# A change to a kernel

A Trainium2 kernel in raw Bass. Each change is traced through the code before it is run; then its result is given, and at the end why.

## The inputs

From the reference program:

~~~python
D_MODEL = 1024
BATCH = 1
SEQ = 2048
DEPTH = 1
DEC_BATCH = 1
DEC_SEQ = 32
PAST_LEN = 1024
CHUNK = 64
D_MIX = D_MODEL
ML_HEADS = 4
ML_DIM = 128
ML_WIDTH = ML_HEADS * ML_DIM
SB_HEADS = 8
SB_DIM = 64
SB_WIDTH = SB_HEADS * SB_DIM
Q_BLOCK = 128
D_FF = 2816
CONV_W = 3
EPS = 1e-6
SPLIT_SIZES = (ML_WIDTH, ML_WIDTH, ML_WIDTH, ML_WIDTH, ML_HEADS, ML_HEADS, SB_WIDTH, SB_WIDTH, SB_WIDTH)
D_IN = 4 * ML_WIDTH + 2 * ML_HEADS + 3 * SB_WIDTH
kernel_name = "hymba_mlstm_stickbreaking_convffn_step"
_drawn_inputs = setup_inputs
def setup_inputs(seed: int = 0) -> dict:
    key = jax.random.key(seed)
    ks = jax.random.split(key, 32)
    nrm = lambda k, shape: jax.random.normal(k, shape, jnp.float32)
    return {
        "x_prompt": nrm(ks[0], (BATCH, SEQ, D_MODEL)),
        "x_sample": nrm(ks[1], (DEC_BATCH, DEC_SEQ, D_MODEL)),
        "c_prompt": nrm(ks[2], (BATCH, D_MODEL)),
        "c_sample": nrm(ks[3], (DEC_BATCH, D_MODEL)),
        "state_mlstm_c": 0.1 * nrm(ks[4], (DEPTH, DEC_BATCH, ML_HEADS, ML_DIM, ML_DIM)),
        "state_mlstm_n": 0.5 * nrm(ks[5], (DEPTH, DEC_BATCH, ML_HEADS, ML_DIM)),
        "state_mlstm_m": 0.5 * nrm(ks[6], (DEPTH, DEC_BATCH, ML_HEADS)),
        "cache_sb_k": nrm(ks[7], (DEPTH, DEC_BATCH, PAST_LEN, SB_HEADS, SB_DIM)),
        "cache_sb_v": nrm(ks[8], (DEPTH, DEC_BATCH, PAST_LEN, SB_HEADS, SB_DIM)),
        "state_ffn_conv": nrm(ks[9], (DEPTH, DEC_BATCH, CONV_W - 1, 2 * D_FF)),
        "w_ada": 0.5 * D_MODEL ** -0.5 * nrm(ks[10], (DEPTH, D_MODEL, 6 * D_MODEL)),
        "b_ada": 0.01 * nrm(ks[11], (DEPTH, 6 * D_MODEL)),
        "norm1_w": 1.0 + 0.02 * nrm(ks[12], (DEPTH, D_MODEL)),
        "w_in": D_MODEL ** -0.5 * nrm(ks[13], (DEPTH, D_MODEL, D_IN)),
        "b_ig": 0.1 * nrm(ks[14], (DEPTH, ML_HEADS)),
        "b_fg": 3.0 + 0.5 * nrm(ks[15], (DEPTH, ML_HEADS)),
        "ml_norm_w": 1.0 + 0.02 * nrm(ks[16], (DEPTH, ML_HEADS, ML_DIM)),
        "sb_q_norm_w": 1.0 + 0.02 * nrm(ks[17], (DEPTH, SB_DIM)),
        "sb_k_norm_w": 1.0 + 0.02 * nrm(ks[18], (DEPTH, SB_DIM)),
        "sb_out_norm_w": 1.0 + 0.02 * nrm(ks[19], (DEPTH, SB_WIDTH)),
        "w_out": D_MIX ** -0.5 * nrm(ks[20], (DEPTH, D_MIX, D_MODEL)),
        "norm2_w": 1.0 + 0.02 * nrm(ks[21], (DEPTH, D_MODEL)),
        "w_up": D_MODEL ** -0.5 * nrm(ks[22], (DEPTH, D_MODEL, 2 * D_FF)),
        "w_conv": CONV_W ** -0.5 * nrm(ks[23], (DEPTH, CONV_W, 2 * D_FF)),
        "b_conv": 0.01 * nrm(ks[24], (DEPTH, 2 * D_FF)),
        "w_down": D_FF ** -0.5 * nrm(ks[25], (DEPTH, D_FF, D_MODEL)),
    }
def setup_inputs(seed=0):
    import zlib
    import numpy as np
    out = dict(_drawn_inputs(seed))
    spreads = {}
    factors = {'cache_sb_k': 4.362,
     'b_fg': 2.693,
     'ml_norm_w': 8.0,
     'sb_q_norm_w': 8.0,
     'sb_k_norm_w': 2.823,
     'sb_out_norm_w': 8.0,
     'norm2_w': 2.784,
     'b_conv': 8.0}
    for name, (base, spread) in spreads.items():
        noise = np.random.default_rng([zlib.crc32(name.encode()), seed]).standard_normal(out[name].shape)
        drawn = base * np.exp(spread * noise) if base else spread * noise
        out[name] = __import__('jax').numpy.asarray(drawn.astype(out[name].dtype))
    for name, factor in factors.items():
        out[name] = (out[name] * factor).astype(out[name].dtype)
    return out
~~~

## The kernel

This version passes the check below. Parts that the changes do not touch are left out, as marked.

~~~python
from contextlib import ExitStack
import itertools
import numpy as np
import concourse.bass as bass
from concourse import mybir
F32 = mybir.dt.float32
F32R = mybir.dt.float32r
ACT = mybir.ActivationFunctionType
ALU = mybir.AluOpType
AX = mybir.AxisListType
P = 128
D = 1024
KD = D // P
SEQ, DEC, PAST = 2048, 32, 1024
NPT = SEQ // P
NT = NPT + 1
TOK = NT * P
MH, MD = 4, 128
SH, SD = 8, 64
W5 = 512
# ... lines 21 to 25 left out
NMOD = 2 * KD
# ... lines 27 to 33 left out
def at_least(eng, sem, value):
    if not (isinstance(value, int) and value <= 0):
        eng.wait_ge(sem, value)
def tok(t):
    return bass.ds(t * P, P)
class Kernel:
# ... lines 40 to 42 left out
    def sem(self, name):
        self.nsem += 1
        self.own.append(self.nc.alloc_semaphore(f"{name}_{self.nsem}"))
        return self.own[-1]
# ... lines 47 to 50 left out
    def sems(self, *names):
        return [self.sem(n) for n in names]
    def scratch(self, name, shape, dt=F32):
        self.d[name] = self.nc.dram_tensor(name, shape, dt, kind="Internal").ap()
        return self.d[name]
def sbuf(nc, ctx, name, shape, dt=F32):
    return ctx.enter_context(nc.sbuf_tensor(name, shape, dt))
def psum(nc, ctx, name, shape):
    return ctx.enter_context(nc.psum_tensor(name, shape, F32))
# ... lines 60 to 66 left out
def turns_of_four(eng, body):
    for t in range(4):
        body(Turn(t, t, 0))
    with eng.Fori(1, NPT // 4 - 1) as q:
        for j in range(4):
# ... lines 72 to 78 stand in the diff
    for dst, which, flip in ((K[:, b], 1, 0), (Q[:, b, 0], 0, 0), (Q[:, b, 1], 0, 1)):
        for half in range(2):
            yield dst[half * SD:(half + 1) * SD], d["qk_T"][which, half ^ flip, h, :, 0:SEQ]
def front(k, c, gc, dec, Q, K):
# ... lines 83 to 88 left out
    NR, NW, NS, NB, NX = 2, 12, 3, 4, 3
    AHEAD = NW - KD
    BY_ACT = 4
    HN = MH * NT
    last = NT - 1
    spans = [(n * W5, W5) for n in range(SEQ // W5)] + [(SEQ, P)]
    thirds = ((0, 172), (172, 342), (342, W5))
    c_in = k.sem("c_loaded")
# ... lines 97 to 103 stand in the diff
    raw_in = [k.sem(f"w_raw_loaded{n}") for n in range(NR)]
    w_low_dve = k.sem("w_low_by_dve")
    w_high, w_low, w_used, summed, taken = k.sems("w_high", "w_low", "w_used", "projected", "psum_taken")
    stored = [k.sem(f"proj_stored{n}") for n in range(NS)]
# ... lines 108 to 110 left out
    turn_stored = [k.sem("turn_stored0"), k.sem("turn_stored1")]
    sample_copied, sample_joined = k.sems("sample_copied", "sample_joined")
    first_in = k.sem("first_head_loaded")
    wg_high, wg_low, gates_summed, gates_taken, pad_stored = k.sems(
        "wg_high", "wg_low", "gates_summed", "gates_taken", "pad_stored")
    gates_stored = [k.sem(f"gates_stored{n}") for n in range(3)]
# ... lines 117 to 123 left out
    with ExitStack() as s:
        with ExitStack() as early:
            h_plain = [sbuf(nc, early, f"h1_plain{n}", [P, KD, TOK]) for n in range(2)]
# ... lines 127 to 153 stand in the diff
        block = s.enter_context(nc.Block())
        ada = h_plain[1][:, :, 0:4 * W5]
        bias, rows = h_plain[0][0:2, 0, 0:4 * W5], h_plain[0][0:2, 1, 0:4 * W5]
        x = lambda t: xs[:, t % NX]
        junk = xs[:, NX]
        xT = lambda t: R[:, 2 * (t % 2):2 * (t % 2) + 2].rearrange("p b n -> p (b n)")
        which = lambda t: slice(int(t == NPT), int(t == NPT) + 1)
        h_raw = lambda t: h_plain[1][:, :, tok(t)]
# ... lines 162 to 165 left out
        grow = lambda n: turnbuf[0:HN, n // 4, n % 4 * P:(n % 4 + 1) * P].bitcast(F32)
        IG, FG, AB, LF, B, RUN, M, U, G, W0, W1, W2 = (grow(n) for n in range(12))
        init, cut_b = ends[:, 0], ends[:, 1]
        end_a, end_b, end_m, before = (row[0:1, 0:HN].rearrange("o (h n) -> o h n", n=NT) for row in (FG, AB, LF, W1))
# ... lines 170 to 173 left out
        def weight(q, part):
            slot = q % NW
            return ring[:, slot, part] if slot < KD else late[:, slot - KD, part]
# ... lines 177 to 184 left out
        def _(sp):
            def load_x(t):
                at_least(sp, x_turned, t - NX + 1)
                sp.dma_start(x(t), d["x_all"][tok(t), :]).then_inc(x_in[t % NX], 16)
            def load_w(q):
                g, kk = divmod(q, KD)
                if q >= NR:
                    low_ready(sp, q - NR)
                sp.dma_start(raw[:, q % NR], d["w_in7"][ORDER[g], kk * P:(kk + 1) * P, :]).then_inc(raw_in[q % NR], 16)
            def store(n):
# ... lines 195 to 199 left out
                sp.dma_start(d["proj_out"][ORDER[g], tok(t), :], stage[:, n % NS]).then_inc(stored[n % NS], 16)
            def load_first_head():
# ... lines 202 to 205 left out
                for q in range(NQ - NR, NQ):
                    low_ready(sp, q)
                for n, (dst, src) in enumerate(head_parts(d, Q, K, 0)):
# ... lines 209 to 222 stand in the diff
                store(t)
                if t == last - 2:
                    for q in range(KD + NR, NW):
                        load_w(q)
            for q in range(NW, 2 * KD):
                load_w(q)
            for g in range(1, NG):
                for t in range(NT):
                    if t % 2 == 0 and t // 2 < AHEAD + NR and g + 1 < NG:
                        load_w((g + 1) * KD + t // 2)
                    if t == last and g + 1 < NG:
                        for kk in range(AHEAD + NR, KD):
                            load_w((g + 1) * KD + kk)
# ... lines 236 to 242 left out
        def _(act):
            copy = lambda to, at: nc.scalar.activation(to, at, ACT.Copy)
            def spread(t):
                act.wait_ge(x_in[t % NX], 16 * (t // NX) + 16)
                at_least(act, x_scaled, t - NX + 1)
                nc.scalar.activation(junk, x(t), ACT.Square, accum_out=st[:, t % NX, 0:1]).then_inc(squared, 1)
                act.wait_ge(squared, t + 1)
                nc.scalar.activation(st[:, t % NX, 1:2], st[:, t % NX, 0:1], ACT.Sqrt, bias=c["eps"][:],
                                     scale=1.0 / D).then_inc(std1_ready, 1)
            def split(q):
                act.wait_ge(raw_in[q % NR], 16 * (q // NR) + 16)
# ... lines 254 to 261 left out
                copy(weight(q, 0), raw[:, q % NR]).then_inc(w_high, 1)
            def shift(t):
# ... lines 264 to 271 left out
                copy(hH[:, :, tok(t)], h_raw(t)).then_inc(h_high, 1)
            def take(n):
# ... lines 274 to 284 left out
                copy(stage[:, n % NS], acc[:, n % NB]).then_inc(sample_copied, 1)
# ... lines 286 to 292 left out
            def take_turned(m):
# ... lines 294 to 297 left out
                copy(qH(m), pT).then_inc(turn_taken, 1)
# ... lines 299 to 312 left out
            act.dma_start(bias, d["b_ada"][:, 0:4 * W5].to_broadcast([2, 4 * W5])).then_inc(small_in, 16)
            act.dma_start(n1[:], d["norm1_T"]).then_inc(small_in, 16)
            act.dma_start(c["norm2"][:], d["norm2_T"]).then_inc(small_in, 16)
            act.dma_start(wg[:], d["w_gate"].rearrange("(k p) n -> p k n", p=P)).then_inc(small_in, 16)
# ... lines 317 to 331 stand in the diff
                        split(q)
                take(t)
                if t + 2 < NT:
                    shift(t + 2)
                if t + 4 < NT:
                    spread(t + 4)
            for q in range(NW, 2 * KD):
                split(q)
            for g in range(1, NG):
                for t in range(NT):
# ... lines 342 to 345 left out
                    if t == last and g + 1 < NG:
# ... lines 347 to 358 left out
        def _(dve):
            v = nc.vector
            def scale_rows(t):
                dve.wait_ge(std1_ready, t + 1)
                v.reciprocal(st[:, t % NX, 2:3], st[:, t % NX, 1:2]).then_inc(rstd1_ready, 1)
                dve.wait_ge(rstd1_ready, t + 1)
                v.tensor_scalar(x(t), x(t), st[:, t % NX, 2:3], None, ALU.mult).then_inc(x_scaled, 1)
# ... lines 366 to 371 left out
            def gate_log():
# ... lines 373 to 381 left out
                v.scalar_tensor_tensor(out=LF, in0=FG, scalar=0.0, in1=AB, op0=ALU.min, op1=ALU.subtract).then_inc(lf_ready, 1)
# ... lines 383 to 385 left out
            def gate_ends():
                dve.wait_ge(ends_turned, 1)
                v.tensor_copy(flat(end_a), R[0:1, 0, 0:HN]).then_inc(ends_taken, 1)
                v.tensor_copy(flat(end_b), R[0:1, 0, P:P + HN]).then_inc(ends_taken, 1)
# ... lines 390 to 403 left out
            def gate_rows():
                dve.wait_ge(before_turned, 1)
                v.tensor_copy(gcol[:, 0:1], R[0:HN, 1, 0:1]).then_inc(before_taken, 1)
                dve.wait_ge(before_taken, 1)
                v.scalar_tensor_tensor(out=M, in0=B, scalar=gcol[:, 0:1], in1=RUN, op0=ALU.add, op1=ALU.max).then_inc(m_ready, 1)
                v.tensor_tensor(G, IG, B, ALU.subtract).then_inc(u_ready, 1)
                dve.wait_ge(m_ready, 1)
                v.tensor_tensor(U, B, M, ALU.subtract).then_inc(u_ready, 1)
                dve.wait_ge(u_ready, 2)
                v.tensor_copy(gcol[:, 1:2], U[:, P - 1:P]).then_inc(dl_ready, 1)
            def gate_columns():
                dve.wait_ge(w_ready, 3)
                v.tensor_scalar(dd[:], c["ident"][0:HN, 0:HN], W0[:, P - 1:P], -1.0, ALU.mult, ALU.mult).then_inc(diag_ready, 1)
                dve.wait_ge(w_turned, 1)
                for q in range(3):
                    src = R[:, 2, q * P:q * P + HN].rearrange("p (h n) -> p n h", h=MH)
                    v.tensor_copy(gc[:, :, q, :], src).then_inc(cols_taken, 1)
                dve.wait_ge(dec_summed, 1)
                v.tensor_copy(dec[:], R[:, 3, 0:HN].rearrange("p (h n) -> p n h", h=MH)).then_inc(cols_taken, 1)
            def turned_low(m):
                dve.wait_ge(turn_taken, m + 1)
                at_least(dve, low_stored, 16 * m)
                v.tensor_tensor(qL, pT, qH(m).bitcast(F32), ALU.subtract).then_inc(turn_low, 1)
            def split_lows(g):
                for q in range((g + 1) * KD, (g + 2) * KD):
                    if by_dve(q):
                        dve.wait_ge(w_high, q + 1)
                        v.tensor_tensor(weight(q, 1), raw[:, q % NR], weight(q, 0).bitcast(F32), ALU.subtract).then_inc(w_low_dve, 1)
            def join_sample(g):
# ... lines 433 to 437 left out
                v.tensor_tensor(at, at, acc[DEC:2 * DEC, n % NB], ALU.add).then_inc(taken if ORDER[g] != 4 else sample_joined, 1)
            def norm(m):
# ... lines 440 to 442 left out
                part = stage[:, n % NS]
                heads = part.rearrange("p (h e) -> p h e", e=SD)
                dve.wait_ge(taken, n + 1)
                v.tensor_tensor(sq[:, m % 2], part, part, ALU.mult).then_inc(squares, 1)
                dve.wait_ge(squares, m + 1)
                v.tensor_reduce(nst[:, m % 2, 0], sq[:, m % 2].rearrange("p (h e) -> p h e", e=SD), AX.X,
                                ALU.add).then_inc(reduced, 1)
                dve.wait_ge(std_ready, m + 1)
                v.reciprocal(nst[:, m % 2, 2], nst[:, m % 2, 1]).then_inc(rstd_ready, 1)
                dve.wait_ge(rstd_ready, m + 1)
                v.tensor_tensor(heads, heads, nst[:, m % 2, 2].unsqueeze(2).to_broadcast([P, SH, SD]),
                                ALU.mult).then_inc(scaled, 1)
                dve.wait_ge(scaled, m + 1)
                g = m // NT
# ... lines 457 to 467 stand in the diff
                for e, (a, b) in enumerate(thirds):
                    at = slice(n * W5 + a, n * W5 + b)
                    op = v.tensor_tensor(rows[:, at], acc[32 * e:32 * e + 2, n, a:b], bias[:, at], ALU.add)
                op.then_inc(rows_ready, 1)
            dve.wait_ge(mod_turned, 1)
            v.tensor_copy(c["mod"][:, 0:NMOD], acc[:, 0, 0:2 * NMOD].rearrange("p (j c) -> p j c", c=2)).then_inc(mod_ready, 1)
            dve.wait_ge(mod_ready, 1)
            v.tensor_scalar(c["A1"][:], c["mod"][:, KD:2 * KD, :], 1.0, None, ALU.add).then_inc(lead, 1)
            dve.wait_ge(lead, 1)
            v.tensor_tensor(c["A1"][:], c["A1"][:], n1[:].unsqueeze(2).to_broadcast([P, KD, 2]), ALU.mult).then_inc(scale1, 1)
# ... lines 478 to 483 stand in the diff
                if t + 3 < NT:
                    scale_rows(t + 3)
            join_sample(0)
            for n, (a, w) in enumerate(spans):
# ... lines 488 to 510 left out
        def _(pool):
            g_ = nc.gpsimd
            def split_low(q):
                pool.wait_ge(w_high, q + 1)
                g_.tensor_tensor(weight(q, 1), raw[:, q % NR], weight(q, 0).bitcast(F32), ALU.subtract).then_inc(w_low, 1)
            def low(t):
                pool.wait_ge(h_high, t + 1)
                to = hL[:, :, tok(t)] if t < NPT else hH[:, :, SEQ + DEC:SEQ + 2 * DEC]
                own = tok(t) if t < NPT else slice(SEQ, SEQ + DEC)
                g_.tensor_tensor(to, h_plain[1][:, :, own], hH[:, :, own].bitcast(F32), ALU.subtract).then_inc(h_low, 1)
# ... lines 521 to 598 left out
        def _(pe):
            mm_, turn_ = nc.tensor.matmul, nc.tensor.transpose
# ... lines 601 to 604 left out
                for kk in range(KD):
                    op = turn_(xT(t)[:, kk * P:(kk + 1) * P], x(t)[:, kk * P:(kk + 1) * P], c["ident"][:])
                op.then_inc(x_turned, 1)
# ... lines 608 to 615 stand in the diff
                    op.then_inc(mod_summed, 1)
                pe.wait_ge(rows_ready, 4)
                for j in range(NMOD):
                    op = turn_(acc[:, 0, 2 * j:2 * j + 2], rows[:, j * P:(j + 1) * P], c["ident"][0:2, 0:2])
                op.then_inc(mod_turned, 1)
            def project(n):
# ... lines 622 to 637 stand in the diff
                pe.wait_ge(wg_low, 1)
                pe.wait_ge(dve_part, NT)
                pe.wait_ge(act_part, NT)
                for n, (a, w) in enumerate(spans):
                    at_least(pe, gates_taken, 2 * n - 6)
                    w = min(w, SEQ + DEC - a)
                    low, at = (hL, a) if a < SEQ else (hH, a + DEC)
                    for kk in range(KD):
                        at_k = kk // 4 * 64 + kk % 4 * 8
                        both = wgHL[:].rearrange("p a b n -> p (a b n)")[:, at_k:at_k + 40]
                        mm_(R[0:40, n % 4, 0:w], both, hH[:, kk, a:a + w], start=(kk == 0), stop=False,
                            skip_group_check=True)
                        op = mm_(R[0:8, n % 4, 0:w], both[:, 0:8], low[:, kk, at:at + w], start=False, stop=(kk == KD - 1),
                                 skip_group_check=True)
                    op.then_inc(gates_summed, 1)
            def turn_ends():
                pe.wait_ge(run_ready, 2)
                turn_(R[0:1, 0, 0:HN], RUN[:, P - 1:P], c["ident"][0:HN, 0:HN])
                turn_(R[0:1, 0, P:P + HN], B[:, P - 1:P], c["ident"][0:HN, 0:HN]).then_inc(ends_turned, 1)
            def turn_before():
                pe.wait_ge(before_ready, 2)
                turn_(R[0:HN, 1, 0:1], flat(before), c["ident"][0:1, 0:1]).then_inc(before_turned, 1)
            def turn_weights():
# ... lines 661 to 665 left out
                mm_(R[:, 3, 0:HN], c["nones"][0:HN, :], dd[:], start=True, stop=True).then_inc(dec_summed, 1)
# ... lines 667 to 694 left out
def attention(k, c, Q, K, rows0, LG0, RU0):
    nc, d = k.nc, k.d
    W4, NPB1 = 4, NPB + 1
    PROMPT, SAMPLE, KEYS, QUERIES = range(4)
# ... lines 699 to 731 left out
    before = lambda h: sum(items[n][0] == SAMPLE or items[n][1] < h for n in scored if items[n][0] != SAMPLE or h > 3)
    NZ, NX, RB, RS, RA, RC, RO = 3, 2, 4, 8, 8, 4, 4
    qk_in = [k.sem("qk_loaded0"), k.sem("qk_loaded1")]
    rest_in = k.sem("later_keys_loaded")
    v_in = [k.sem("v_loaded0"), k.sem("v_loaded1")]
# ... lines 737 to 741 left out
    taken = [k.sem("turned_taken_by_act"), k.sem("turned_taken_by_dve")]
    stored = [k.sem(f"o_stored{n}") for n in range(RO)]
    rows0_set, rows0_in = k.sems("first_rows_set", "first_rows_loaded")
    with ExitStack() as s:
        S = sbuf(nc, s, "aS", [P, RS, W5])
        C = sbuf(nc, s, "aC", [P, RC, SEQ + 1])
        A = sbuf(nc, s, "aA", [P, RA, W5])
        of = sbuf(nc, s, "aof", [P, RO, 2 * SD])
        OT = sbuf(nc, s, "aOT", [P, 2, 2 * P])
        xq = sbuf(nc, s, "bxq", [P, W5])
        xk = sbuf(nc, s, "bxk", [P, NPB1, W5])
# ... lines 753 to 758 stand in the diff
        sbuf(nc, s, "ak_place", [P, 2 * SEQ])
        halves = sbuf(nc, s, "ahalves", [P, SD])
# ... lines 761 to 763 left out
        X = psum(nc, s, "a_x", [P, NX, W5])
# ... lines 765 to 776 left out
        def last(n):
# ... lines 778 to 791 left out
        def part(ring, depth, n):
# ... lines 793 to 805 left out
        def _(sp):
            def load(h):
                if h == 0:
                    load_values(h)
                    rest = slice(2 * W5, SEQ)
                    for dst, src in itertools.islice(head_parts(d, Q, K, 0), 2):
                        sp.dma_start(dst[:, rest].bitcast(F32), src[:, rest]).then_inc(rest_in, 16)
                else:
                    at_least(sp, z_ready, before(h - 1))
                    for dst, src in head_parts(d, Q, K, h):
                        sp.dma_start(dst.bitcast(F32), src).then_inc(qk_in[h % 2], 16)
# ... lines 817 to 822 left out
            def load_sample():
                own = tok(NPT)
                sp.dma_start(xq[:], d["proj_out"][5, own, :]).then_inc(past_k_in, 16)
                for x, g, cache, sem in ((xk, 6, "past_k", past_k_in), (vs, 3, "past_v", past_v_in)):
                    sp.dma_start(x[:, 0:NPB], d[cache].rearrange("(b p) n -> p b n", p=P)).then_inc(sem, 16)
                    sp.dma_start(x[:, NPB], d["proj_out"][g, own, :]).then_inc(sem, 16)
                sp.wait_ge(sample_set, 3)
                sp.wait_ge(rows0_set, 2)
                for n in range(3):
                    sp.dma_start(rows0[:, n].rearrange("p h e -> p (h e)"), d["proj_out"][n, tok(0), :]).then_inc(rows0_in, 16)
                sp.dma_start(LG0[0:1], d["ug_d"][0:1, :, tok(0)]).then_inc(rows0_in, 16)
                sp.dma_start(RU0[1:2], d["ug_d"][1:2, :, tok(0)]).then_inc(rows0_in, 16)
                sp.dma_start(d["o_d"][SEQ + DEC:, :], ofs[0:P - DEC].rearrange("p h n -> p (h n)")).then_inc(sample_stored, 16)
            def store(n):
                kind, h, i, g = items[n]
                sp.wait_ge(o_taken, both(n) + 1)
                if kind == PROMPT:
                    p = prompt_duo(n) % RO
                    for e, row_ in enumerate(duos[h][names[both(n)][2]]):
                        sp.dma_start(d["o_d"][tok(row_), h * SD:(h + 1) * SD], of[:, p, e * SD:(e + 1) * SD]).then_inc(stored[p], 16)
# ... lines 843 to 858 left out
            for n in range(RO):
                sp.wait_ge(stored[n], 16 * SH * NPT // RO)
# ... lines 861 to 880 left out
        def _(act):
            def passing(n, m):
                act.wait_ge(z_ready, m + 1)
                at_least(act, left_ready, m - RB + 1)
                nc.scalar.activation(part(B, RB, n), part(Z, NZ, n), ACT.Sigmoid, scale=-1.0).then_inc(pass_ready, 1)
            def stopping(n, m):
                if m >= RS:
                    act.wait_ge(turned, scored[m - RS] + 1)
                nc.scalar.activation(part(S, RS, n), part(Z, NZ, n), ACT.Sigmoid).then_inc(stop_ready, 1)
# ... lines 890 to 949 left out
        def _(pool):
# ... lines 951 to 955 left out
            nc.gpsimd.memset(LG0[:], 1.0).then_inc(rows0_set, 1)
            nc.gpsimd.memset(RU0[:], 1.0).then_inc(rows0_set, 1)
# ... lines 958 to 964 left out
        def _(pe):
# ... lines 966 to 991 left out
            def turn(n):
                kind, a, i, g = items[n]
                if kind in (KEYS, QUERIES):
                    pe.wait_ge(past_k_in, 48)
                    src, parts = (xk[:, a] if kind == KEYS else xq), 4
                else:
                    pe.wait_ge(w_ready, rank[n] + 1)
                    src, parts = part(S, RS, n), len(blocks(n))
# ... lines 1000 to 1004 left out
            def av(n, m):
# ... lines 1006 to 1014 left out
                weight = part(A, RA, n)
                at = side(n) * P
                for j, b in enumerate(blocks(n)):
                    if kind == PROMPT:
                        e = b % 2
                        lead = g == (i - 1) // W4 and j == 1 if e else top(n) and j == 0
# ... lines 1021 to 1030 left out
            def turn_out(n, m):
# ... lines 1032 to 1038 left out
                for e, row_ in enumerate(duos[h][names[both(n)][2]]):
                    used = slice(0, SD if row_ == 0 else P)
                    mm = nc.tensor.matmul(O[:, both(n) % 2, 2 * P + e * SD:2 * P + (e + 1) * SD], OT[used, p % 2, e * P:(e + 1) * P],
                                          halves[used], start=True, stop=True, skip_group_check=True)
                mm.then_inc(out_turned, 1)
            for n in steps:
                every(turn, n - 3)
                scores(turn_out, n - 8)
                scores(z, n + 4)
                scores(batch, n - 6)
def mlstm_output_ffn(k, c, gc, dec, rows0, LG0, RU0, upL, o3, res2, y2):
    nc, d = k.nc, k.d
    MA = MD + 1
    qkv_in = [k.sem("qkv_loaded0"), k.sem("qkv_loaded1")]
    ug_in = [k.sem("ug_loaded0"), k.sem("ug_loaded1")]
    stored = [k.sem("h_stored0"), k.sem("h_stored1")]
    (ones_ready, state_in, k_scaled, q_weighted, v_ready, vw_ready, turned, q_taken, k_taken, qw_taken, d_ready, s_ready,
# ... lines 1056 to 1061 left out
    w_in = [k.sem("w_ada_loaded0"), k.sem("w_ada_loaded1")]
    wo_in = [k.sem("w_out_loaded0"), k.sem("w_out_loaded1")]
# ... lines 1064 to 1068 left out
    y_in = [k.sem(f"tile_loaded{n}") for n in range(4)]
    res_in = [k.sem("residual_loaded0"), k.sem("residual_loaded1")]
    x1_stored = [k.sem("x1_stored0"), k.sem("x1_stored1")]
    h2_stored = [k.sem("h2_stored0"), k.sem("h2_stored1")]
# ... lines 1073 to 1079 left out
    NV = 5
    WT = (SEQ + DEC) // NV
# ... lines 1082 to 1091 left out
    NR = 8
    ND = 2 * NT
    SWITCH = NT
    RANGE = 2 * KD * WT
    TILE = 2 * NF * P
    raw_in = [k.sem("w_up_loaded0"), k.sem("w_up_loaded1")]
    h_in = [k.sem(f"h2_loaded{n}") for n in range(NV)]
    row_in = [k.sem(f"w_down_loaded{n}") for n in range(NR)]
    act_in = [k.sem(f"act_loaded{n}") for n in range(3)]
    x_in = [k.sem("x1_loaded0"), k.sem("x1_loaded1")]
    y_stored = [k.sem("y_stored0"), k.sem("y_stored1")]
    second_low = [k.sem("second_w_low_even"), k.sem("second_w_low_odd")]
# ... lines 1104 to 1108 left out
    groups_in = [k.sem(f"w_down_group_loaded{n}") for n in range(5)]
# ... lines 1110 to 1112 left out
    GAP = 1680
    LATER = 14 * D
    with ExitStack() as s:
        with ExitStack() as over:
            down_acc = psum(nc, over, "dacc", [P, 2, W5])
            up_acc = psum(nc, over, "facc", [P, NV, W5])
        with ExitStack() as over:
            xT = psum(nc, over, "exT", [P, D])
            yT = psum(nc, over, "eyT", [P, D])
            acc = psum(nc, over, "eacc", [P, 2, D])
        pN = psum(nc, s, "mpN", [P, 2, W5])
        pD = psum(nc, s, "mpD", [P, W5])
# ... lines 1125 to 1140 stand in the diff
            ends = sbuf(nc, over, "fends", [P, 2, 2, 2 * NF])
            ends_t = sbuf(nc, over, "fends_t", [4 * NF, 2, P])
        with ExitStack() as over:
            sbuf(nc, over, "fskip2", [P, 4 * RANGE + GAP])
            U = sbuf(nc, over, "fU", [P, 2, NU])
            V = sbuf(nc, over, "fV", [P, 2, SEQ + DEC])
        with ExitStack() as over:
            sbuf(nc, over, "fskip3", [P, 4 * RANGE + GAP])
            third_plain = sbuf(nc, over, "dthird_plain", [P, TILE])
        with ExitStack() as over:
            sbuf(nc, over, "fskip4", [P, 4 * RANGE + GAP])
# ... lines 1152 to 1160 left out
        with ExitStack() as over:
# ... lines 1162 to 1165 left out
        with ExitStack() as over:
# ... lines 1167 to 1169 left out
            mix = sbuf(nc, over, "emix", [P, 2, D])
            res = sbuf(nc, over, "ex", [P, 2, D])
            xn = sbuf(nc, over, "exn", [P, 2, D])
# ... lines 1173 to 1186 stand in the diff
        mod_rows = sbuf(nc, s, "mmod_rows", [2, NM * P])
        x = [rows0, sbuf(nc, s, "mx1", [P, 3, MH, MD])]
        LG = [LG0, sbuf(nc, s, "mLG1", [2, MH, P])]
        RU = [RU0, sbuf(nc, s, "mRU1", [2, MH, P])]
# ... lines 1191 to 1194 left out
        T = sbuf(nc, s, "mT", [P, 2, 3, MH, P])
# ... lines 1196 to 1223 left out
        hH = [h[w][:, 0] for w in range(NV)]
        hL = [h[w][:, 1] for w in range(NV)]
# ... lines 1226 to 1255 left out
        def cols(n):
# ... lines 1257 to 1259 left out
        def _(sp):
            def load(i):
                at_least(sp, y_turned, i.t - 3)
                sp.dma_start(y[:, i.j, 0:W5], d["h_d"][tok(i.t), :]).then_inc(y_in[i.j], 16)
                sp.dma_start(y[:, i.j, W5:], d["o_d"][tok(i.t), :]).then_inc(y_in[i.j], 16)
                sp.dma_start(o_at(i.j), d["proj_out"][4, tok(i.t), :]).then_inc(y_in[i.j], 16)
            def residual(i):
                at_least(sp, x1_ready, i.t - 1)
                sp.dma_start(res[:, i.u], d["x_all"][tok(i.t), :]).then_inc(res_in[i.u], 16)
# ... lines 1269 to 1293 left out
            def store_tiles(a, b, sem):
                sp.dma_start(d["act_d"][a:b, :, LAST, :].rearrange("t p e -> p t e"),
                             V[:, 0, a * P:b * P].rearrange("p (t e) -> p t e", e=P)).then_inc(sem, 16)
# ... lines 1297 to 1300 left out
            def second_row(kk):
                if kk >= NR:
                    sp.wait_ge(second_low[kk % 2], (kk - NR) // 2 + 1)
                sp.dma_start(ring[kk % NR], d["w_down"][kk * P:(kk + 1) * P, W5:]).then_inc(row_in[kk % NR], 16)
# ... lines 1305 to 1307 left out
            def load_x(n):
                at_least(sp, out_ready, n - 1)
                sp.dma_start(res2[:, n % 2], d["x1_d"][tok(n % NT), cols(n)]).then_inc(x_in[n % 2], 16)
            def load_h(w):
                for u in range(2):
                    sp.wait_ge(h2_stored[u], 16 * len(range(u, covered(w), 2)))
                sp.dma_start(hL[w].bitcast(F32), d["h2_d"][:, :, window(w)]).then_inc(h_in[w], 16)
            sp.dma_start(C[1][:], d["c_init"]).then_inc(state_in, 16)
            sp.dma_start(mod_rows[:], d["b_ada"][:, NMOD * P:].to_broadcast([2, NM * P])).then_inc(bias_in, 16)
            def body(t, u, r, first):
# ... lines 1318 to 1321 left out
                for n in range(3):
                    sp.dma_start(x[u][:, n].rearrange("p h e -> p (h e)"), d["proj_out"][n, tok(t), :]).then_inc(qkv_in[u], 16)
                sp.wait_ge(ones_ready, 2)
                sp.dma_start(LG[u][0:1], d["ug_d"][0:1, :, tok(t)]).then_inc(ug_in[u], 16)
                sp.dma_start(RU[u][1:2], d["ug_d"][1:2, :, tok(t)]).then_inc(ug_in[u], 16)
# ... lines 1327 to 1352 left out
            for n in range(2):
                src = d["mods"][n:n + 1, (2 * KD - NMOD) * P:(3 * KD - NMOD) * P]
                sp.dma_start(gate[:, n], src.to_broadcast([P, D])).then_inc(gate_in, 16)
# ... lines 1356 to 1393 left out
            for n in range(2):
                src = d["mods"][n:n + 1, (5 * KD - NMOD) * P:(6 * KD - NMOD) * P]
# ... lines 1396 to 1473 left out
        def _(act):
            def spread(i):
                act.wait_ge(y_in[i.j], 48 * i.q + 48)
                at_least(act, rstd_ready, i.t - 3)
                for h in range(MH + 1):
                    span = slice(h * MD, (h + 1) * MD) if h < MH else slice(W5, D)
                    op = nc.scalar.activation(sq[:, span], y[:, i.j, span], ACT.Square, accum_out=st[:, i.j, 0, h:h + 1])
                op.then_inc(summed, 1)
                act.wait_ge(summed, i.t + 1)
                nc.scalar.activation(st[:, i.j, 2, 0:MH], st[:, i.j, 0, 0:MH], ACT.Sqrt, bias=c["eps"][:], scale=1.0 / MD)
                nc.scalar.activation(st[:, i.j, 2, MH:MH + 1], st[:, i.j, 0, MH:MH + 1], ACT.Sqrt, bias=c["eps"][:],
                                     scale=1.0 / W5).then_inc(std_ready, 1)
# ... lines 1486 to 1496 left out
            def scale_rows(i):
                act.wait_ge(inverse_ready, i.t + 1)
                at_least(act, x1_turned, i.t - 1)
                nc.scalar.activation(xn[:, i.u], mix[:, i.u], ACT.Copy, scale=xst[:, i.u, 2:3]).then_inc(x1_scaled, 1)
# ... lines 1501 to 1895 left out
        def _(pe):
# ... lines 1897 to 1904 left out
            def tile_slot(i):
# ... lines 1906 to 1912 left out
                passes = ((yH, wH), (yH, wL)) if sample(i) else ((yH, wH), (yL, wH), (yH, wL))
                for half in range(2):
                    cols = slice(half * W5, (half + 1) * W5)
# ... lines 1916 to 1946 left out
            def down(n):
# ... lines 1948 to 1950 left out
                for kk in range(NF):
# ... lines 1952 to 1959 left out
                    passes = ((0, hi), (0, lo)) if t == NPT else ((0, hi), (1, hi), (0, lo))
# ... lines 1961 to 2001 left out
            def numerator(chunk):
                t, u, r = chunk
                last = isinstance(t, int) and t == NPT
# ... lines 2005 to 2049 left out
            for q, (w, j) in enumerate(by_range()):
                pe.wait_ge(h_low, w + 1)
# ... lines 2052 to 2076 left out
def build(nc, dram):
    with ExitStack() as ctx:
# ... lines 2079 to 2087 left out
        k.scratch("gates_d", [8, TOK])
        c = {}
        for name, shape, dt in (("ident", [P, P], F32), ("ident_r", [P, P], F32R), ("far_r", [P, P], F32R),
# ... lines 2091 to 2093 left out
            c[name] = sbuf(nc, ctx, name, shape, dt)
        gc = sbuf(nc, ctx, "gate_cols", [P, NT, 3, MH])
        dec = sbuf(nc, ctx, "decay", [P, NT, MH])
        with ExitStack() as over:
            sbuf(nc, over, "under", [P, UNDER])
            Q = sbuf(nc, over, "aq", [P, 2, 2, SEQ], F32R)
            sbuf(nc, over, "between", [P, BETWEEN])
            K = sbuf(nc, over, "ak", [P, 2, SEQ], F32R)
        front(k, c, gc, dec, Q, K)
        k.end_phase()
        with ExitStack() as over:
            upL = sbuf(nc, over, "fwL", [P, 2, KD, P], F32R)
            o3 = sbuf(nc, over, "eo3", [P, W5])
        with ExitStack() as over:
            res2 = sbuf(nc, over, "dx", [P, 2, W5])
            y2 = sbuf(nc, over, "dy", [P, 2, W5])
        rows0 = sbuf(nc, ctx, "mx0", [P, 3, MH, MD])
        LG0 = sbuf(nc, ctx, "mLG0", [2, MH, P])
        RU0 = sbuf(nc, ctx, "mRU0", [2, MH, P])
        attention(k, c, Q, K, rows0, LG0, RU0)
        k.end_phase()
        mlstm_output_ffn(k, c, gc, dec, rows0, LG0, RU0, upL, o3, res2, y2)
        k.end_phase()
OUTS = {
    "y_out": [TOK, D],
    "conv_out": [2, 4 * NF, P],
    "m_out": [2, MH, 1],
    "c_out": [2, P, MH, MD + 1],
    "proj_out": [7, TOK, W5],
}
def layout(i):
# ... lines 2125 to 2127 left out
    cols = lambda a, n: f(np.asarray(a).reshape(n, P).T)
# ... lines 2129 to 2175 left out
    for n, shape in OUTS.items():
# ... lines 2177 to 2180 left out
~~~

## The check

Each version is built for the chip and then run in the instruction-level simulator with its race detector on. The run must end, and the outputs must be finite and agree with the reference within bounds. A version can fail by a data race, a semaphore race, a deadlock, NaN or inf, wrong values, a read of memory that it has not written, or a refusal by the build. The simulator fills memory that was never written with NaN and refuses most reads of bytes that still belong to an earlier tile.

## Change 1, to the kernel above

~~~diff
--- before.py
+++ after.py
@@ -72,7 +72,7 @@
             body(Turn(4 * q + j, j, q))
     for t in range(NPT - 4, NT):
         body(Turn(t, t % 4, t // 4))
-UNDER = 2 * KD * TOK + 4
+UNDER = 2 * KD * TOK + P
 BETWEEN = KD * W5
 def head_parts(d, Q, K, h):
     b = h % 2
@@ -97,7 +97,7 @@
     small_in, zero, sig_ready, silu_ready, mod_summed, rows_ready, mod_turned, mod_ready, lead, scale1 = k.sems(
         "small_loaded", "constants_set", "sigmoid_ready", "silu_ready", "mod_summed", "mod_rows_ready", "mod_turned",
         "mod_ready", "scale_plus_one", "scale_ready")
-    ada_in = [k.sem(f"w_ada_loaded{n}") for n in range(4)]
+    ada_in = [k.sem(f"w_ada_loaded{n}") for n in range(16)]
     x_in = [k.sem(f"x_loaded{n}") for n in range(NX)]
     squared, std1_ready, rstd1_ready, x_scaled, x_turned, act_part, dve_part, h_high, h_low = k.sems(
         "x_squared", "x_std", "x_rstd", "x_scaled", "x_turned", "h_act_part", "h_dve_part", "h_high", "h_low")
@@ -127,27 +127,29 @@
             xs = sbuf(nc, early, "px", [P, NX + 1, D])
         hH = sbuf(nc, s, "h1H", [P, KD, TOK], F32R)
         hL = sbuf(nc, s, "h1L", [P, KD, TOK], F32R)
-        sbuf(nc, s, "pspare", [P, 4])
+        sbuf(nc, s, "pspare", [P, P])
         late = sbuf(nc, s, "plate", [P, NW - KD, 2, W5], F32R)
         ring = sbuf(nc, s, "pring", [P, KD, 2, W5], F32R)
         raw = sbuf(nc, s, "praw", [P, NR, W5])
         stage = sbuf(nc, s, "pstage", [P, NS, W5])
         turnbuf = sbuf(nc, s, "pturn", [P, 3, W5], F32R)
-        nst = sbuf(nc, s, "pnst", [P, 2, 3, SH])
         nw = sbuf(nc, s, "pnw", [P, 2, SD])
         st = sbuf(nc, s, "pst", [P, NX, 3])
-        cT = sbuf(nc, s, "pcT", [P, KD, 2])
-        sg = sbuf(nc, s, "psg", [P, KD, 2])
         n1 = sbuf(nc, s, "pn1", [P, KD])
         wg = sbuf(nc, s, "pwg", [P, KD, 8])
         wgHL = sbuf(nc, s, "pwgHL", [P, 2, 2, 4 * 8], F32R)
         gb = sbuf(nc, s, "pgb", [HN, 2])
         gcol = sbuf(nc, s, "pgcol", [HN, 2])
         ones = sbuf(nc, s, "pones", [HN, P])
-        dd = sbuf(nc, s, "pdd", [HN, HN])
         ends = sbuf(nc, s, "pends", [1, 2, MH, NT])
         m0 = sbuf(nc, s, "pm0", [1, MH])
         m_end = sbuf(nc, s, "pm_end", [1, 2, MH])
+        with ExitStack() as over:
+            cT = sbuf(nc, over, "pcT", [P, KD, 2])
+            sg = sbuf(nc, over, "psg", [P, KD, 2])
+        nst = sbuf(nc, s, "pnst", [P, 2, 3, SH])
+        with ExitStack() as over:
+            dd = sbuf(nc, over, "pdd", [HN, HN])
         pad = sbuf(nc, s, "ppad", [8, P - DEC])
         acc = psum(nc, s, "pacc", [P, NB, W5])
         R = psum(nc, s, "pR", [P, 4, W5])
@@ -209,14 +211,19 @@
                     at = slice(0, 2 * W5 if n < 2 else SEQ)
                     sp.dma_start(dst[:, at].bitcast(F32), src[:, at]).then_inc(first_in, 16)
             sp.dma_start(cT[:], d["c_T"]).then_inc(c_in, 16)
-            for t in range(NX):
+            for t in range(NX - 1):
                 load_x(t)
             src = d["w_ada"].rearrange("(k p) n -> p k n", p=P)
-            first_weights = ((0, 1), (), (2, 3), range(4, KD + NR))
             for n in range(4):
-                sp.dma_start(ada[:, :, n * W5:(n + 1) * W5], src[:, :, n * W5:(n + 1) * W5]).then_inc(ada_in[n], 16)
-                for q in first_weights[n]:
-                    load_w(q)
+                cols = slice(n * W5, (n + 1) * W5)
+                for e in range(4):
+                    two = slice(2 * e, 2 * e + 2)
+                    sp.dma_start(ada[:, two, cols], src[:, two, cols]).then_inc(ada_in[4 * n + e], 16)
+                load_w(2 * n)
+                load_w(2 * n + 1)
+            load_x(NX - 1)
+            for q in range(KD, KD + NR):
+                load_w(q)
             for t in range(NT):
                 if t + NX < NT:
                     load_x(t + NX)
@@ -317,15 +324,16 @@
             act.wait_ge(c_in, 16)
             nc.scalar.activation(sg[:], cT[:], ACT.Sigmoid).then_inc(sig_ready, 1)
             act.wait_ge(zero, 9)
-            for t in range(NX):
+            for t in range(NX - 1):
                 spread(t)
-            act.wait_ge(small_in, 64)
-            copy(wgHL[:, :, 0], wg[:].rearrange("p (a k) n -> p a (k n)", a=2)).then_inc(wg_high, 1)
             for q in range(KD):
                 split(q)
             for t in range(2):
                 shift(t)
-            spread(NX)
+            for t in range(NX - 1, NX + 1):
+                spread(t)
+            act.wait_ge(small_in, 64)
+            copy(wgHL[:, :, 0], wg[:].rearrange("p (a k) n -> p a (k n)", a=2)).then_inc(wg_high, 1)
             for t in range(NT):
                 if t == last - 1:
                     for q in range(KD, NW):
@@ -457,11 +465,8 @@
                 v.tensor_tensor(heads, heads, nw[:, g:g + 1, :].to_broadcast([P, SH, SD]), ALU.mult).then_inc(weighted, 1)
             dve.wait_ge(sig_ready, 1)
             v.tensor_tensor(c["silu_c"][:], cT[:], sg[:], ALU.mult).then_inc(silu_ready, 1)
-            for t in range(NX):
+            for t in range(NX - 1):
                 scale_rows(t)
-            dve.wait_ge(wg_high, 1)
-            v.tensor_tensor(wgHL[:, :, 1], wg[:].rearrange("p (a k) n -> p a (k n)", a=2), wgHL[:, :, 0].bitcast(F32),
-                            ALU.subtract).then_inc(wg_low, 1)
             dve.wait_ge(small_in, 64)
             for n in range(4):
                 dve.wait_ge(mod_summed, n + 1)
@@ -478,6 +483,10 @@
             dve.wait_ge(scale1, 1)
             for t in range(2):
                 shift(t)
+            scale_rows(NX - 1)
+            dve.wait_ge(wg_high, 1)
+            v.tensor_tensor(wgHL[:, :, 1], wg[:].rearrange("p (a k) n -> p a (k n)", a=2), wgHL[:, :, 0].bitcast(F32),
+                            ALU.subtract).then_inc(wg_low, 1)
             for t in range(NT):
                 if t + 2 < NT:
                     shift(t + 2)
@@ -608,8 +617,9 @@
             def modulate():
                 pe.wait_ge(silu_ready, 1)
                 for n in range(4):
-                    pe.wait_ge(ada_in[n], 16)
                     for kk in range(KD):
+                        if kk % 2 == 0:
+                            pe.wait_ge(ada_in[4 * n + kk // 2], 16)
                         for e, (a, b) in enumerate(thirds):
                             op = mm_(acc[32 * e:32 * e + 2, n, a:b], c["silu_c"][:, kk, :], ada[:, kk, n * W5 + a:n * W5 + b],
                                      start=(kk == 0), stop=(kk == KD - 1))
@@ -622,16 +632,19 @@
                 g, t = divmod(n, NT)
                 at_least(pe, taken, n - NB + 1)
                 if g == 0:
-                    pe.wait_ge(h_low, t + 1)
+                    pe.wait_ge(*((h_high, 1) if t == 0 else (h_low, t + 1)))
                 passes = ((hH, 0), (hL, 0), (hH, 1)) if t < NPT else ((hH, 0), (hH, 1))
-                for kk in range(KD):
+                order = [(kk, *p) for kk in range(KD) for p in passes]
+                if n == 0:
+                    order = [p for p in order if p[1] is hH] + [p for p in order if p[1] is hL]
+                for j, (kk, h, w) in enumerate(order):
                     q = g * KD + kk
-                    if t == 0:
+                    if t == 0 and w == 0 and h is hH:
                         low_ready(pe, q)
-                    for part, (h, w) in enumerate(passes):
-                        op = mm_(acc[:, n % NB], h[:, kk, tok(t)], weight(q, w), start=(kk == 0 and part == 0),
-                                 stop=(kk == KD - 1 and part == len(passes) - 1))
-                    if t == last and kk < KD - 1:
+                    if n == 0 and h is hL and kk == 0:
+                        pe.wait_ge(h_low, 1)
+                    op = mm_(acc[:, n % NB], h[:, kk, tok(t)], weight(q, w), start=(j == 0), stop=(j == len(order) - 1))
+                    if t == last and kk < KD - 1 and w == 1:
                         op.then_inc(w_used, 1)
                 op.then_inc(summed, 1)
             def gates():
@@ -753,6 +766,7 @@
         qs = sbuf(nc, s, "bq", [P, SH // 2, P])
         ks = sbuf(nc, s, "bk", [P, SH // 2, NPB1 * P])
         vs = sbuf(nc, s, "bv", [P, NPB1, W5])
+        sbuf(nc, s, "apad", [P, P - 4])
         sbuf(nc, s, "aq_place", [P, 4 * SEQ])
         V = sbuf(nc, s, "av", [P, 2, NPT, SD])
         B = sbuf(nc, s, "aB", [P, RB, W5])
@@ -1125,16 +1139,18 @@
         pS = psum(nc, s, "mpS", [P, W5])
         pm = psum(nc, s, "mpm", [P, W5])
         pT = psum(nc, s, "mpT", [P, 3, W5])
-        def four_ranges(name, shape, dt):
+        def four_ranges(name, shape, dt, lead=0):
             with ExitStack() as over:
+                if lead:
+                    sbuf(nc, over, f"{name}_lead", [P, lead])
                 one = sbuf(nc, over, f"{name}1", shape, dt)
-                sbuf(nc, over, f"{name}_gap", [P, GAP])
+                sbuf(nc, over, f"{name}_gap", [P, GAP - lead])
                 return one, *[sbuf(nc, over, f"{name}{w}", shape, dt) for w in range(2, NV)]
         h = [None, *four_ranges("fh", [P, 2, KD, WT], F32R)]
-        freed = [None, *four_ranges("dfreed", [P, RANGE], F32R)]
-        freed_plain = [None, *four_ranges("dfreed_plain", [P, RANGE], F32)]
+        freed = [None, *four_ranges("dfreed", [P, RANGE], F32R, 16)]
+        freed_plain = [None, *four_ranges("dfreed_plain", [P, RANGE], F32, 16)]
         with ExitStack() as over:
-            sbuf(nc, over, "fskip1", [P, RANGE])
+            sbuf(nc, over, "fskip1", [P, RANGE + 16])
             cw = sbuf(nc, over, "fcw", [P, 2 * NF, 3])
             cb = sbuf(nc, over, "fcb", [P, 2 * NF])
             cs = sbuf(nc, over, "fcs", [P, 2 * NF, 2])
@@ -1173,14 +1189,15 @@
             h2 = sbuf(nc, over, "eh2", [P, 2, KD, P])
             h[0] = sbuf(nc, over, "fh0", [P, 2, KD, WT], F32R)
             raw = sbuf(nc, over, "fraw", [P, 2, KD, P])
+            sbuf(nc, over, "fspare", [P, 8])
             upH = sbuf(nc, over, "fwH", [P, 2, KD, P], F32R)
         with ExitStack() as over:
-            sbuf(nc, over, "fskip5", [P, LATER])
+            sbuf(nc, over, "fskip5", [P, LATER + 8])
             freed[0] = sbuf(nc, over, "dfreed0", [P, RANGE], F32R)
             rows18 = sbuf(nc, over, "drows18", [P, 2, 2, W5], F32R)
             down_gate = sbuf(nc, over, "dgate", [P, 2, D])
         with ExitStack() as over:
-            sbuf(nc, over, "fskip6", [P, LATER])
+            sbuf(nc, over, "fskip6", [P, LATER + 8])
             freed_plain[0] = sbuf(nc, over, "dfreed_plain0", [P, RANGE])
             rows18_plain = sbuf(nc, over, "drows18_plain", [P, 2, 2, W5])
         wa = sbuf(nc, s, "mwa", [P, 2, KD, 2 * P])
~~~

### Trace

1. Hunks in order.
- `UNDER` gains 124 floats (base of Q and K).
- `ada_in` goes from 4 to 16 semaphores.
- `pspare` goes from 4 to 128 floats. `cT`/`sg` now share bytes with `nst`, and `dd` shares bytes with `pad`.
- SP order: two x tiles first, then sixteen `ada` pieces with two weight loads per `n`, then x(2), then q 8 and 9.
- ACT: spreads 2 and 3 and the `wg_high` copy move after `shift(1)`.
- DVE: `scale_rows(2)` and `wg_low` move after `shift(1)`.
- PE `modulate` waits per pair of kk. `project` reorders tile 0 and waits `h_high` first.
- Attention gets `apad` of 124 floats.
- Last phase: `freed[1]` and the `fskip1` tiles move 16 floats; `fspare`, `fskip5` and `fskip6` get 8.

2. Do Q and K still lie on their places? In front, the two h tiles take 2\*8\*2176 = 34816 floats, and with `pspare` 128, `late` starts at 34944 = the new `UNDER`. Q takes 8192 floats (late 4096 plus half of ring), `BETWEEN` 4096 is the other half of ring, and K 4096 = raw 1024 + stage 1536 + turnbuf 1536. In attention: rows0/LG0/RU0 2560, aS 4096, aC 8196, aA 4096, aof 512, aOT 512, xq 512, xk 4608, qs 512, ks 4608, vs 4608 sum to 34820, the old value. Adding P - 4 = 124 gives 34944. V 2048 + B 2048 fill the 4096 between. The placements agree.

3. Does moving `late` expose `xs`? `xs` lies at 34816..38912 and `ring` now starts at 34944+4096 = 39040, past it. `late` still overlaps `xs`. Its first writer is `split(8)` at t = last-1 = 15 on ACT; `shift(16)` was issued at t = 14, and it consumes the last turned x. ACT's last junk write was `spread(16)` at t = 12. No early writer of late appears.

4. Space in front: removed are 16+16 (cT, sg now under nst's 48) and 68 (dd under pad's 96), so growth is 124-32-68 = 24 floats, 96 bytes per partition. The visible front total is 51328 + 48+128+9+8+64+128+2+2+128+136+4+8+96 = 52089 floats, plus gc 204 and dec 68 = 52361 floats, 209444 bytes. The usable space is about 208 KiB, leaving about 3,400 bytes, or about 850 floats, for the `c` constants. Their list is partly omitted: ident, ident_r and far_r use 384, leaving about 460 for nones, mod, silu_c, A1, norm2, eps and others. It cannot be closed; the trimming by overlay suggests that the limit was counted. This stays a risk.

5. Overlay cT/sg with nst. Writers of cT and sg: the c_T DMA and the Sigmoid. The last reader is DVE's silu multiply. `nst` is first written by DVE `tensor_reduce` in `norm`, far after DVE waited `mod_summed`, which PE raises after `silu_ready`. ACT's write to nst follows `reduced`. Ordered by completion semaphores.

6. Overlay dd with pad. `dd` is written after `w_ready` 3. Those weights come from gate rows in `gates_d` [8, TOK], and the pad columns of that array are what `pad` stores. The rows load needs `pad_stored`; its wait line is left out, but without it the gate rows would already be read ahead of their pad. `pad` is filled before its store, so nothing writes pad after dd. Closed as far as the lines show.

7. Can SP deadlock? `load_w(2)` waits low of 0, and `load_w(7)` waits low of 5. Low q needs `w_high` from ACT `split(q)`. ACT before splitting needs c_in, zero and x_in[0], x_in[1]; the loads behind c_in and x_in[0], x_in[1] are issued by SP beforehand. Split(q) needs raw_in only. PE, waiting for ada piece 15, is not an ancestor of the first eight splits. The pool order is left out; the old SP already needed low of 0 and 1 before ada 3, now also 2 and 3. Then `load_x(2)` needs no x_turned, and loads 8 and 9 need low 6 and 7.

8. ACT spread(2) waits x_in[2] = 16, issued after `load_w(7)`: fine. ACT spread(3) waits x_in[0] = 32, from SP `load_x(3)`, which waits x_turned 1; PE turned x(0) for `shift(0)`, already passed on ACT. `x_scaled` 1 is reached from `scale_rows(0)`. The st slot 0 rewrite is behind x_scaled 1.

9. DVE: after `shift(1)`, `scale_rows(2)` needs std1_ready 3 from spread(2), then `wg_high` needs spread(3). Neither needs further DVE work: spread(3) wants x_scaled 1. No cycle. Numbering stays: the loop continues with scale_rows(3) and spread(4). DVE reads `wg` after its own small_in 64; ACT waits small_in 64 before its copy. ACT's shifts use A1 and mod through scale1, which DVE raises after small_in.

10. `modulate`: kk 0,2,4,6 wait ada_in[4n+0..3] at 16; each semaphore has one DMA, whose destination is kk pair `two`. n = 3, kk = 6 gives index 15, written with e = 3. Full 16 means landed, by the Trainium skill's page "DMA: Bandwidth & Descriptors".

11. `project(0)`: the order is hH passes for kk 0..7 with w 0,1, then hL for kk 0..7. `low_ready` runs at each (hH,0), before (hH,1), and ring highs are implied by lows. `h_high` 1 covers hH tile 0. hL waits `h_low` 1 at kk = 0. Start is on j = 0 over the full [P, W5] output, stop on j = 23. Bank 0 was read by DVE's mod copy; h_high 1 needs the shifted tile, which needs A1 and so scale1, after that copy. No collision. For t = last, w_used rises on (hH,1) for kk 0..6: seven, as before; the other tiles keep their pass order.

12. Last phase. `freed[1]` moves 16 floats into the gap, `cw` starts at RANGE+16. cw 132, cb 44, cs 88, ends 176, ends_t 256 sum to 696, +16 = 712 < 1680. `freed[2..4]` stay, since lead 16 is taken out of the gap. freed and freed_plain use the same lead, so aliases agree. `freed[0]`, `freed_plain[0]` and their rows18 both move by 8, as `upH` does. The users of those bytes at other times are left out, so this is not fully checked.

13. Weighing: no fault is met on the printed lines. The remaining risks are front's SBUF total and unseen overlays of the shifted freed tiles. The riskiest new access is project(0) reading hH before the low part, closed by `h_high` 1 and by `pe.wait_ge(h_low, 1)` ahead of hL. The forecast is a pass.

Verdict before the run: it passes the check (chance of passing: 77 in 100).

### Result

The version failed with a data race.

~~~text
RaceCondition: Single-core race (core 0)
WRITE(aB) without proper synchronization with prior op READ(ak) which is PE instruction #3287, but this WRITE is only synchronized with PE instructions through #3283.
Prior Instruction I-11715 :  PE Matmult wait:S[stop_ready_114]>=3 out=[dt.float32@a_z_set+1024:[[1536, 128], [1, 512]]] in=[dt.float32r@ak_set:[[4096, 128], [1, 512]], dt.float32r@aq_set+512:[[8192, 128], [1, 128]]] start_tensor_calc=True stop_tensor_calc=False tile_size=(128, 128) tile_position=(0, 0) 
Current Instruction I-6410 : ACT Activation wait:S[z_ready_112]>=4 out=[dt.float32@aB_set+1536:[[2048, 128], [1, 512]]] in=[dt.float32@a_z_set:[[1536, 128], [1, 512]], 0, -1, 0] func=ActivationFunctionType.Sigmoid  update:S[pass_ready_113]++1
~~~

## Trying a fix

The ACT write, I-6410, fills `aB` columns 1536 to 2047 once `z_ready` reaches 4; PE read #3287, I-11715, takes the first 512 columns of `ak`, and ACT is ordered only through #3283. Both tiles share bytes. Step 2 summed raw sizes: `aC` has 8196 floats, 32784 bytes, no multiple of 32, so it takes a padded slot (8200 floats at 32-byte padding). The old `UNDER` and `pspare`, also ending in 4, were padded alike. The change made those multiples of 128, but `apad`, 124 floats, is padded again to 128. Attention then reaches 34952, not 34944, and `aB` ends 8 floats inside `ak`. The prefix must be exactly 34944. A place of RC * SEQ + P floats over `aC` replaces both padded sizes, whatever the padding unit. The shifts in `freed`, `fskip1`, `fskip5` and `fskip6` are 32-byte multiples.

~~~diff
--- before.py
+++ after.py
@@ -758,5 +758,7 @@
     with ExitStack() as s:
         S = sbuf(nc, s, "aS", [P, RS, W5])
-        C = sbuf(nc, s, "aC", [P, RC, SEQ + 1])
+        with ExitStack() as over:
+            C = sbuf(nc, over, "aC", [P, RC, SEQ + 1])
+        sbuf(nc, s, "aC_place", [P, RC * SEQ + P])
         A = sbuf(nc, s, "aA", [P, RA, W5])
         of = sbuf(nc, s, "aof", [P, RO, 2 * SD])
@@ -767,5 +769,4 @@
         ks = sbuf(nc, s, "bk", [P, SH // 2, NPB1 * P])
         vs = sbuf(nc, s, "bv", [P, NPB1, W5])
-        sbuf(nc, s, "apad", [P, P - 4])
         sbuf(nc, s, "aq_place", [P, 4 * SEQ])
         V = sbuf(nc, s, "av", [P, 2, NPT, SD])
~~~

The place takes 8320 floats over the 8196 of `aC`; with the other 26624 the prefix is 34944, every term a multiple of 128 floats. `aq_place` then lies on Q, and V with `aB` ends exactly where `ak` starts. Attention's total shrinks by the excess. The overlay repeats the idiom already used for Q and K. Left risks are a second fault in front's new order or in left-out users of the last phase's shifted tiles. Chance of passing: 88 in 100.

The patched version passed the check.

The pass confirms that the mismatched prefix caused the overlap and that the patch cures it in the simulator; the patched version was not run on a chip. It adds no wait and gives up no part of the change except `apad`, which `aC_place` replaces. The run does not measure the 32-byte unit. "whatever the padding unit" is too wide: 34944 stays exact only for units that divide 512 bytes.

## Why change 1 failed

Here `aB` and `ak` are meant to be disjoint and need no semaphore between them. `aB` stays off `ak` as long as attention's prefix is no longer than front's, and equal prefixes also keep `aq_place` on Q, so that `V` stays off Q. The rule that each allocation is rounded up to 32 bytes is inferred from the failure. Under it both prefixes were 34824 in the starting kernel, which protected the pair. A chip given the same addresses would be harmed: sigmoid results overwrite keys that later score matmuls still read, whichever order this pair takes. The list of items is left out, so the later reads are inferred from the many query tiles that need the first keys; the report itself names one read.

The trace in hindsight. Step 2 went wrong: "Adding P - 4 = 124 gives 34944 ... The placements agree." It added nominal shapes and assumed that `sbuf` packs tensors without rounding.

The printed shapes gave the warning. `aC` is 32784 bytes and `apad` 496; neither is a multiple of 32. The old `UNDER`, 139280 bytes, is not one either, while the new one, 139776, is. One odd size on each side had become two on one side and none on the other.

Step 4's growth of 24 floats is also nominal. Rounded to 32 bytes, `pspare` adds 120, `cT`/`sg` return 32 and `dd` returns 72, so it is 16. Its total of 52361 floats is nominal too: the same rounding adds 31 floats for `st`, `gb`, `gcol`, `m0`, `gc` and `dec`, and leaves about 820 for the constants, not about 850. Step 1 is wrong on one move: `spread(3)`, printed as `spread(NX)`, already stood after `shift(1)`; only `spread(2)` and the `wg_high` copy moved past it. Step 12's fit below 1680 survives rounding. Step 13 named the `project(0)` read as the riskiest access and left the moved `aB`/`K` boundary out. The patched version passed without touching that read.

To carry over. Where two phases place one buffer by separate chains of raw allocations, add both chains with every tensor rounded as the allocator rounds it (32 bytes fits this case), and recheck whenever a size in either chain changes, above all when a spacer changes from or to a size that is not a multiple.
